# A change to a kernel

A Trainium2 kernel in raw Bass. Each change is traced through the code before it is run; then its result is given, and at the end why.

## The inputs

From the reference program:

~~~python
D_MODEL = 1024
BATCH = 1
SEQ = 256
DEPTH = 2
DEC_BATCH = 8
DEC_SEQ = 1
PAST_LEN = 2048
PAGE_SIZE = 128
MIX_DIM = 2 * D_MODEL
RWKV_DIM = MIX_DIM // 2
RWKV_HEAD = 64
RWKV_HEADS = RWKV_DIM // RWKV_HEAD
DECAY_LORA = 64
AAA_LORA = 64
GATE_LORA = 160
RWKV_PROJ = 3 * RWKV_DIM + DECAY_LORA + AAA_LORA + GATE_LORA
RWKV_GN_EPS = 64e-5
SC_DIM = MIX_DIM // 4
SC_WIDTH = 3
SC_PROJ = 3 * SC_DIM
SSM_DIM = MIX_DIM // 4
SSM_HEADDIM = 64
SSM_HEADS = SSM_DIM // SSM_HEADDIM
SSM_GROUPS = 2
SSM_STATE = 128
SSM_CONV = 4
SSM_CONV_DIM = SSM_DIM + 2 * SSM_GROUPS * SSM_STATE
SSM_PROJ = SSM_DIM + SSM_CONV_DIM + SSM_HEADS
SSD_CHUNK = 128
IN_COLS = RWKV_PROJ + SC_PROJ + SSM_PROJ
D_FF = 2816
NORM_EPS = 1e-6
kernel_name = 'hymba_rwkv7_shortconv_mamba2_macaron_step'
~~~

The reference program's inputs, by name, type and shape:

~~~text
x_prompt: float32 [1, 256, 1024]
x_sample: float32 [8, 1, 1024]
state_rwkv_shift: float32 [2, 8, 3360]
state_rwkv_wkv: float32 [2, 8, 16, 64, 64]
state_sc_buf: float32 [2, 8, 2, 512]
state_ssm_conv: float32 [2, 8, 3, 1024]
state_ssm: float32 [2, 8, 8, 64, 128]
norm_ffn1: float32 [2, 1024]
ffn1_w_in: float32 [2, 1024, 5632]
ffn1_w_out: float32 [2, 2816, 1024]
norm_mix: float32 [2, 1024]
w_in: float32 [2, 1024, 6440]
rwkv_mu: float32 [2, 3360]
rwkv_w0: float32 [2, 1024]
rwkv_w2: float32 [2, 64, 1024]
rwkv_a0: float32 [2, 1024]
rwkv_a2: float32 [2, 64, 1024]
rwkv_g2: float32 [2, 160, 1024]
rwkv_k_k: float32 [2, 1024]
rwkv_k_a: float32 [2, 1024]
rwkv_r_k: float32 [2, 16, 64]
rwkv_ln_w: float32 [2, 1024]
rwkv_ln_b: float32 [2, 1024]
sc_conv_w: float32 [2, 3, 512]
sc_norm: float32 [2, 512]
ssm_conv_w: float32 [2, 4, 1024]
ssm_conv_b: float32 [2, 1024]
ssm_dt_bias: float32 [2, 8]
ssm_A_log: float32 [2, 8]
ssm_D: float32 [2, 8]
ssm_norm: float32 [2, 512]
w_out: float32 [2, 2048, 1024]
norm_ffn2: float32 [2, 1024]
ffn2_w_in: float32 [2, 1024, 5632]
ffn2_w_out: float32 [2, 2816, 1024]
norm_final: float32 [1024]
~~~

## The kernel

This version passes the check below. Parts that the changes do not touch are left out, as marked.

~~~python
from contextlib import ExitStack
import numpy as np
import concourse.bass as bass
from concourse import mybir
F32 = mybir.dt.float32
F32R = mybir.dt.float32r
ALU = mybir.AluOpType
ACT = mybir.ActivationFunctionType
AX = mybir.AxisListType
P = 128
D = 1024
T = 256
NS = 8
# ... lines 14 to 18 left out
HS = 64
RT = 8
# ... lines 21 to 28 left out
C = 64
# ... lines 30 to 34 left out
LEVELS = (2, 4, 8, 16, 32)
# ... lines 36 to 45 left out
def shape_constants():
# ... lines 47 to 54 left out
    parts["eye2"] = (j == k) * 1.0
# ... lines 56 to 69 left out
def head_rows(pe, out, ident, m, rows):
    for o in range(2):
        mm = pe.matmul(out[o * HS:(o + 1) * HS], ident[0:8, 2 * m + o:2 * m + o + 1].to_broadcast([8, HS]), rows, start=True, stop=True)
# ... lines 73 to 92 left out
    def s(self, name):
        if name not in self.named:
            self.named[name] = self.sem(name)
        return self.named[name]
# ... lines 97 to 109 left out
class Stream:
    RING = 4
    def __init__(self, st, kp, pieces, halves, raw_ring=4, on_dve=None, buffers=None, resident=(), made=None):
# ... lines 113 to 123 left out
        self.used = st.sem("half_used")
        self.on_dve = [n % 2 == 1 if on_dve is None else n in on_dve for n in range(len(halves))]
        self.last, self.landed, total = {}, [], [0] * raw_ring
# ... lines 127 to 147 left out
    def split_hi(self, act, n):
# ... lines 149 to 153 left out
        if n >= self.RING:
            act.wait_ge(self.used, n - self.RING + 1)
        act.activation(self.hi[n % self.RING][:, 0:k, 0:w], self._raw(n), ACT.Copy).then_inc(self.hi_ready, 1)
# ... lines 157 to 163 left out
    def product(self, pe, n, out, x_hi, x_lo, start=True, stop=True, ready=None, part=None):
# ... lines 165 to 178 left out
        if k - 1 in part:
            mm.then_inc(self.used, 1)
# ... lines 181 to 197 left out
class Norm(Follower):
# ... lines 199 to 205 left out
    def act_hi(self, act, k):
        if self.x_ready is not None:
            act.wait_ge(self.x_ready, k + 1)
        act.activation(self.h_hi[:, k], self.env.x[:, k], ACT.Copy, scale=self.gain(k)).then_inc(self.hi_done, 1)
# ... lines 210 to 217 left out
    def dve_fold(self, dve):
        dve.wait_ge(self.squared, 1)
        for i, w in enumerate((4, 2, 1)):
            if i:
                dve.wait_ge(self.folded, i)
            dve.tensor_tensor(self.sq[:, 0:w], self.sq[:, 0:w], self.sq[:, w:2 * w], ALU.add).then_inc(self.folded, 1)
# ... lines 224 to 237 left out
class NextInput(Follower):
# ... lines 239 to 244 left out
    def act_hi(self, act, k):
        act.wait_ge(self.x_ready, k + 1)
        act.activation(self.env.in_hi[:, k], self.env.x[:, k], ACT.Copy, scale=self.gain(k)).then_inc(self.hi_done, 1)
# ... lines 248 to 251 left out
    def act_side(self, act):
        act.wait_ge(self.weights_in, 32)
        act.activation(self.env.first_hi[:], self.env.first_raw[0][:, :, 0:P], ACT.Copy).then_inc(self.first_hi_done, 1)
# ... lines 255 to 282 left out
class Ffn:
# ... lines 284 to 299 left out
    def act(self, act):
# ... lines 301 to 307 left out
        def hidden_hi(m):
            act.wait_ge(self.hid_done, m + 1)
            act.activation(g_hi[:, m], hid[:, m % 2], ACT.Copy).then_inc(self.ghi_done, 1)
# ... lines 311 to 329 left out
    def dve(self, dve):
# ... lines 331 to 333 left out
        def gate(m):
            dve.wait_ge(ws.used, base + 2 * m + 1)
# ... lines 336 to 338 left out
        def hidden(m):
            dve.wait_ge(self.silu_done, m + 1)
            dve.wait_ge(ws.used, base + 2 * m + 2)
# ... lines 342 to 361 left out
        for mt in range(KT):
# ... lines 363 to 367 left out
            dve.wait_ge(ws.used, n + 1)
# ... lines 369 to 372 left out
            dve.scalar_tensor_tensor(out=env.x[:, mt], in0=pr[:, mt % 2], scalar=0.5, in1=env.x[:, mt],
                                     op0=ALU.mult, op1=ALU.add).then_inc(self.x_added, 1)
# ... lines 375 to 388 left out
    def pe(self, pe):
        ws, base, env, norm = self.ws, self.base, self.env, self.norm
        g_hi, g_lo = self.buf["hid_hi"], self.buf["hid_lo"]
        for n in range(FFN_IN):
# ... lines 393 to 395 left out
            elif self.bank_free is not None:
# ... lines 397 to 417 left out
class Vectors:
    def __init__(self, st, env, layer, d, place, at):
        self.env = env
        sem = lambda name: st.sem(f"vec_{name}")
        self.rows = place("vector_rows", at, [P, 2, P])
# ... lines 423 to 428 left out
        for which, group in ((0, ROWS_A), (1, ROWS_B)):
            for name, n in group:
# ... lines 431 to 435 left out
                loads.append((self.rows[row:row + full, which, :], src[0:full * P].rearrange("(r f) -> r f", f=P)))
                if full < n:
                    loads.append((self.rows[row + full:row + n, which, 0:RWKV_PROJ - full * P],
# ... lines 439 to 445 left out
    def pool(self, pool):
        pool.memset(self.rows[:], 0.0).then_inc(self.zeroed, 1)
# ... lines 448 to 455 left out
    def pe(self, pe):
        env, ps = self.env, self.env.ps
# ... lines 458 to 460 left out
        pe.transpose(ps[:, 4, 0:P], self.rows[:, 0, :], ident)
        pe.transpose(ps[:, 4, P:P + nb], self.rows[0:nb, 1, :], ident[0:nb, 0:nb])
# ... lines 463 to 471 left out
    def dve(self, dve):
        env, ps = self.env, self.env.ps
# ... lines 474 to 481 left out
        dve.tensor_scalar(env.omu[:], env.col("rwkv_mu", 0, XT), -1.0, 1.0, ALU.mult, ALU.add).then_inc(self.derived, 1)
        dve.tensor_scalar(env.oka[:], env.col("rwkv_k_a", 0, RT), -1.0, 1.0, ALU.mult, ALU.add).then_inc(self.derived, 1)
# ... lines 484 to 546 left out
class Final(Follower):
# ... lines 548 to 553 left out
    def act_hi(self, act, k):
# ... lines 555 to 557 left out
        act.activation(env.fin_x[:, k], env.x[:, k], ACT.Copy, scale=env.gains[:, DEPTH * KT + k:DEPTH * KT + k + 1]).then_inc(self.gained, 1)
    def act_side(self, act):
        act.activation(self.env.fin_rs[:, 3:4], self.env.eps[:, 2:3], ACT.Sqrt).then_inc(self.table, 1)
    def dve_lo(self, dve, k):
# ... lines 562 to 567 left out
        dve.tensor_tensor(env.fin_sum[:], env.fin_sq[:, 0] if k == 1 else env.fin_sum[:], env.fin_sq[:, k], ALU.add).then_inc(self.summed, 1)
# ... lines 569 to 595 left out
    def act_end(self, act):
# ... lines 597 to 602 left out
        act.activation(env.fin_rows[:, 0, :], env.ps[:, 4:6, :].rearrange("p b c -> p (b c)"), ACT.Copy, scale=env.fin_rs[:, 0:1]).then_inc(self.copied, 1)
        act.activation(env.fin_sample_rows[:, 0:512], env.ps[0:NS, 0, :], ACT.Copy, scale=env.fin_rs[0:NS, 2:3]).then_inc(self.copied, 1)
# ... lines 605 to 620 left out
def conv_prompt(dve, s, dst, src, taps, width, done, first=0):
    for j in range(first, width):
# ... lines 623 to 625 left out
        else:
            if j > first:
                dve.wait_ge(s, done)
            dve.scalar_tensor_tensor(out=dst, in0=x, scalar=taps(j), in1=dst, op0=ALU.mult, op1=ALU.add).then_inc(s, 1)
        done += 1
    return done
def conv_sample(dve, s, dst, tmp, srcs, taps):
    wide = lambda a: a.unsqueeze(2).to_broadcast(list(dst.shape))
    dve.tensor_tensor(dst, srcs[0], wide(taps(0)), ALU.mult).then_inc(s, 1)
    done = 1
    for j in range(1, len(srcs)):
        dve.wait_ge(s, done)
        dve.tensor_tensor(tmp, srcs[j], wide(taps(j)), ALU.mult).then_inc(s, 1)
        dve.wait_ge(s, done + 1)
        dve.tensor_tensor(dst, dst, tmp, ALU.add).then_inc(s, 1)
# ... lines 641 to 643 left out
def front_stage(nc, env, mix, layer, d):
    with Stage(nc, f"front{layer}") as st:
        s, ps, at = st.s, env.ps, mix.place
        ident, mean, head = env.const("ident"), env.const("mean"), env.const("head")
        neg = env.const("neg")
        half = (slice(0, HS), slice(HS, P))
        A, B, CB, DB, EB = 3, 4, 5, 6, 7
# ... lines 651 to 676 left out
        outer = at("outer", 45664, [P, NS, P])
# ... lines 678 to 689 left out
        last = mix.last
# ... lines 691 to 708 left out
        with nc.Block() as block:
# ... lines 710 to 781 left out
            def _(act):
                def gates(p):
# ... lines 784 to 798 left out
                    act.activation(mix.g[:, p], ps[:, EB, 0:N], ACT.Copy).then_inc(s("lora_read"), 1)
                def side(act):
# ... lines 801 to 805 left out
                    for slot in range(2, 12):
                        yield slot
                        if slot < 10:
                            i = slot - 2
                            act.wait_ge(evicted, i + 2)
                            act.activation(xa[:, i, 0:T], xbc[:, i, 0:T], ACT.Copy, scale=env.col("ssm_conv_w", i)).then_inc(s("tap0"), 1)
# ... lines 812 to 816 left out
                        if slot == 9:
                            act.wait_ge(s("tok_ps"), 1)
                            act.activation(tok[:], ps[:, A, 0:32].rearrange("p (a h) -> p a h", a=4), ACT.Copy).then_inc(s("tok_in"), 1)
                    yield 13
                    act.wait_ge(s("btok_ps"), 1)
                    act.activation(btok[:].rearrange("p c g n -> p (c g n)"), ps[:, A, :], ACT.Copy).then_inc(s("btok_done"), 1)
# ... lines 823 to 843 left out
                    act.activation(spread[:], ps[:, DB, 0:64].rearrange("p (m e) -> p m e", m=4), ACT.Copy).then_inc(s("spread_in"), 1)
                    for m in range(4):
# ... lines 846 to 848 left out
                        for b in range(NS):
                            act.activation(hst[:, m, b], hst[:, m, b], ACT.Copy, scale=spread[:, m, b:b + 1]).then_inc(s("hst_decayed"), 1)
                    for m in range(4):
# ... lines 852 to 860 left out
                        for b in range(NS):
                            act.activation(outer[:, b], ps[:, B + b // 4, (b % 4) * P:(b % 4 + 1) * P], ACT.Copy,
                                           scale=xs_dt[:, m, b:b + 1]).then_inc(s("outer_in"), 1)
                        if m == 0:
                            act.wait_ge(s("hfin_ps"), 1)
                            act.activation(btok[:].rearrange("p c g n -> p (c g n)"), ps[:, EB, :], ACT.Copy).then_inc(s("hfin_done"), 1)
# ... lines 867 to 878 left out
                    act.activation(sc_rows[:], ps[0:18, A, :], ACT.Copy).then_inc(s("rows_done"), 1)
                    for a in range(2):
                        act.activation(cv_rows[:, a * 512:(a + 1) * 512], ps[0:27, DB + a, :], ACT.Copy).then_inc(s("rows_done"), 1)
# ... lines 882 to 917 left out
                for n, (kind, m) in enumerate(tiles):
                    more.go(n)
                    ws.split_hi(act, base + n + 4)
                    if kind in ("rwkv", "tail"):
                        q, w = order.index(m), P if kind == "rwkv" else 32
                        act.wait_ge(evicted, n + 1)
                        act.activation(mix.xs[0:w, m], prev[0:w, q % 2, 1:1 + N], ACT.Copy,
                                       scale=env.omu[0:w, m:m + 1]).then_inc(kept, 1)
                        act.activation(last[0:w, m], prev[0:w, q % 2, T:T + 9], ACT.Copy).then_inc(last_in, 1)
                more.finish()
            @block.vector
            def _(dve):
                def shift(m):
                    q, w = order.index(m), P if m < XT - 1 else 32
                    dve.wait_ge(kept, q + 1)
                    dve.scalar_tensor_tensor(out=mix.xs[0:w, m, 0:T], in0=prev[0:w, q % 2, 0:T],
                                             scalar=env.col("rwkv_mu", m)[0:w], in1=mix.xs[0:w, m, 0:T],
                                             op0=ALU.mult, op1=ALU.add).then_inc(shifted, 1)
                def shift_samples(m, count):
# ... lines 937 to 939 left out
                    dve.tensor_tensor(mix.xs[:, m:m + count, T:N], mix.xs[:, m:m + count, T:N], env.shift[:, m:m + count],
                                      ALU.add).then_inc(samples, 1)
                def evict(n, kind, m):
                    bank = ps[:, n % 3, 0:N]
                    dve.wait_ge(ws.used, base + n + 1)
# ... lines 945 to 961 left out
                def sample(m):
                    dve.wait_ge(s("outer_in"), NS * (m + 1))
                    dve.wait_ge(s("hst_decayed"), NS * (m + 1))
                    dve.tensor_tensor(hst[:, m], hst[:, m], outer[:], ALU.add).then_inc(s("hst_done"), 1)
                    dve.wait_ge(s("hst_done"), m + 1)
                    dve.wait_ge(s("bc_ps"), 2 * (m // 2) + 2)
                    for h in range(2):
                        crow = ps[:, DB if h else A, :].rearrange("p (b n) -> p b n", n=P)
                        dve.tensor_tensor(outer[:, 4 * h:4 * h + 4], hst[:, m, 4 * h:4 * h + 4], crow, ALU.mult).then_inc(s("smp_c"), 1)
                def sample_out(m):
                    dve.wait_ge(s("smp_c"), 2 * m + 2)
                    dve.tensor_reduce(ym[:, m, T:N], outer[:], AX.X, ALU.add).then_inc(s("smp_sum"), 1)
                    dve.wait_ge(s("smp_sum"), m + 1)
                    dve.scalar_tensor_tensor(out=ym[:, m, T:N], in0=xa[:, m, T:N], scalar=env.dcol[:, m:m + 1],
                                             in1=ym[:, m, T:N], op0=ALU.mult, op1=ALU.add).then_inc(s("smp"), 1)
                def side(dve):
# ... lines 978 to 980 left out
                    dve.tensor_scalar(dt[:], dt[:], env.heads[:, 0:1], None, ALU.add).then_inc(s("dt_step"), 1)
# ... lines 982 to 984 left out
                    for i in range(8):
# ... lines 986 to 990 left out
                        if i == 2:
                            dve.wait_ge(s("dt_act"), 2)
                            dve.scalar_tensor_tensor(out=dt[:], in0=dt[:], scalar=0.0, in1=dv[:], op0=ALU.max,
                                                     op1=ALU.add).then_inc(s("dt_step"), 1)
# ... lines 995 to 997 left out
                            dve.tensor_tensor_scan(cum[:], one_row[:], da[:, 0:T], 0.0, ALU.mult, ALU.add).then_inc(s("cum_done"), 1)
# ... lines 999 to 1001 left out
                    n = conv_sample(dve, s("smp_conv"), xa[:, :, T:N], outer[:, 0, 0:8 * NS].rearrange("p (m b) -> p m b", b=NS),
# ... lines 1003 to 1005 left out
                    dve.tensor_tensor(xa[:, :, T:N], xa[:, :, T:N], env.col("ssm_conv_b", 0, 8).unsqueeze(2).to_broadcast([P, 8, NS]),
                                      ALU.add).then_inc(s("smp_conv"), 1)
# ... lines 1008 to 1013 left out
                    for j in range(4):
                        yield 14 + 2 * j
                        for h in (2 * j, 2 * j + 1):
# ... lines 1017 to 1020 left out
                            dve.scalar_tensor_tensor(out=seg[:, h % 2, 0:T], in0=ps[:, A, c0:c0 + T], scalar=tok[:, 0, h:h + 1],
                                                     in1=neg[:, 0:T], op0=ALU.subtract, op1=ALU.add).then_inc(s("seg_done"), 1)
                            dve.scalar_tensor_tensor(out=seg[:, h % 2, T:384], in0=ps[:, A, c0 + P:c0 + T], scalar=tok[:, 1, h:h + 1],
                                                     in1=neg[:, T:384], op0=ALU.subtract, op1=ALU.add).then_inc(s("seg_done"), 1)
# ... lines 1025 to 1039 left out
                    for m in range(4):
                        dve.scalar_tensor_tensor(out=ym[:, m, 0:T], in0=xa[:, m, 0:T], scalar=env.dcol[:, m:m + 1],
                                                 in1=ps[:, B + m // 2, (m % 2) * T:(m % 2) * T + T], op0=ALU.mult,
                                                 op1=ALU.add).then_inc(s("y_done"), 1)
# ... lines 1044 to 1057 left out
                    for m in range(4):
                        yield 28 + 2 * m + m // 2
                        if m == 3:
                            dve.wait_ge(s("sc_ms"), 1)
                            dve.tensor_scalar(sc_root[:], ps[:, EB, 0:N], D / SC, NORM_EPS, ALU.mult, ALU.add).then_inc(s("sc_read"), 1)
# ... lines 1063 to 1096 left out
                    for g in range(2):
                        dve.wait_ge(s("ssm_ms"), g + 1)
                        dve.tensor_scalar(root[:, g], ps[:, B + g, 0:N], D / 256, NORM_EPS, ALU.mult, ALU.add).then_inc(s("ssm_read"), 1)
                    def cumulate(p):
# ... lines 1101 to 1104 left out
                        dve.tensor_tensor_scan(mix.cum[:, p].rearrange("p c t -> p (c t)"), env.const("scan"),
                                               mix.cum[:, p].rearrange("p c t -> p (c t)"), 0.0, ALU.mult,
                                               ALU.add).then_inc(s("cum_sum"), 1)
# ... lines 1108 to 1178 left out
            def _(pe):
# ... lines 1180 to 1185 left out
                def side(pe):
# ... lines 1187 to 1208 left out
                    for j in range(5):
# ... lines 1210 to 1212 left out
                        elif j < 4:
# ... lines 1214 to 1222 left out
                        for h in (2 * j - 2, 2 * j - 1):
# ... lines 1224 to 1228 left out
                            y = ps[half[h % 2], B + h // 4, (h // 2 % 2) * T:(h // 2 % 2) * T + T]
# ... lines 1230 to 1360 left out
def back_stage(nc, env, mix, layer, d):
    LV, V = len(LEVELS), 5
    KK, DEC, MB, KEY, REC = range(V)
    with Stage(nc, f"back{layer}") as st:
        s, ps, at = st.s, env.ps, mix.place
# ... lines 1366 to 1376 left out
        xt = st.sb("inverse_t", [P, 3, 4, C])
        t1 = st.sb("n_x", [P, 4, C])
# ... lines 1379 to 1383 left out
        vecs, last = mix.vecs, mix.last
# ... lines 1385 to 1391 left out
        rows = st.sb("sample_rows", [P, V, NS, HS])
        prod, outer = st.sb("prod", [P, NS, HS]), st.sb("outer", [P, 2, NS, HS])
        sav = st.sb("sample_sa", [P, NS])
        state, fin = st.sb("sample_wkv", [P, 2, NS, HS]), st.sb("final_state", [C, 2, P])
        r, k, v = mix.xs[:, 0:8], mix.xs[:, 8:16], mix.xs[:, 16:24]
        ident, cau, eye2 = env.const("ident"), env.const("cau2"), env.const("eye2")
        first, levels = env.const("first"), env.const("levels")
        half = (slice(0, C), slice(C, P))
# ... lines 1400 to 1402 left out
        STEPS = 8
        M0, R0, G0, Y0 = 0, P, 2 * P, 3 * P
        def load_row(e, m, n):
            for h in range(2):
                e.dma_start(rows[half[h], n].rearrange("p b j -> p (b j)"),
                            d["row_scratch"][n, 2 * m + h].rearrange("b j -> (b j)").unsqueeze(0).to_broadcast([C, NS * HS])
                            ).then_inc(s(f"row{n}_in"), 16)
        T1B, UB, GB, WB, EB = 0, 1, 3, 5, 6
# ... lines 1411 to 1427 left out
        norm3 = Norm(st, env, "ffn2", lambda k: env.col("norm_ffn2", k), 7, over("ffn2_h_hi", 54912, [P, KT, N], F32R),
                     over("ffn2_h_lo", 63360, [P, KT, N], F32R), over("ffn2_rs", 71808, [P, N]),
                     over("ffn2_squares", 23232, [P, KT, N]), over("ffn2_root", 31680, [P, N]), x_ready=s("x_added"))
        def out_bank_free(pe, n):
            pe.wait_ge(s("x_added"), (3, 4, 5, 1)[n])
        norm4 = NextInput(st, env, layer + 1) if layer + 1 < DEPTH else Final(st, env, d, None)
        ffn = Ffn(st, env, "ffn2", ws, OUT_HALVES, norm3, over, out_bank_free, following=norm4)
        norm4.x_ready = ffn.x_added
        with nc.Block() as block:
            @block.sync
            def _(sp):
                row_mem = d["row_scratch"]
                sp.wait_ge(s("turned"), 2)
                flat = rows[:].rearrange("p v b j -> p (v b j)")
                for n in range(V):
                    sp.dma_start(row_mem[n].rearrange("f b j -> b f j"),
                                 flat[n * NS:(n + 1) * NS, 0:D].rearrange("b (f j) -> b f j", j=HS)).then_inc(s("scratch"), 16)
                for m in range(2):
                    sp.dma_start(state[:, m], sin[m]).then_inc(s(f"state{m}_in"), 16)
                sp.wait_ge(s("scratch"), 16 * V)
                for n in range(V):
                    load_row(sp, 0, n)
                for m in range(RT):
                    if m == 6:
# ... lines 1452 to 1458 stand in the diff
                            sp.wait_ge(s("step"), STEPS * m + used)
                        if m + 1 < RT:
                            load_row(sp, m + 1, n)
                        if n == KEY:
                            sp.wait_ge(s("step"), STEPS * m + 6)
                            sp.dma_start(sout[m], state[:, m % 2]).then_inc(s("stored"), 16)
                    if m + 2 < RT:
                        sp.wait_ge(s("stored"), 16 * (m + 1))
                        sp.dma_start(state[:, m % 2], sin[m + 2]).then_inc(s(f"state{m % 2}_in"), 16)
                for p in range(3, len(pieces)):
                    ws.load(sp, p)
                sp.wait_ge(ws.used, OUT_HALVES)
                if layer + 1 < DEPTH:
                    norm4.sp_weights(sp, d["ffn1_w_in"])
                else:
                    norm4.sp(sp)
                sp.wait_ge(s("stored"), 16 * RT)
            @block.gpsimd
            def _(pool):
                def weigh(p):
                    b4 = p % 4
                    pool.wait_ge(s("pq_done"), 2 * p)
                    if p >= 4:
                        pool.wait_ge(s("transfer_in"), 2 * (p - 3))
# ... lines 1483 to 1491 left out
                def level(p, i):
                    n = LV * p + i
# ... lines 1494 to 1498 left out
                def key_row(m):
                    pool.wait_ge(s(f"row{KEY}_in"), 32 * (m + 1))
                    if m:
                        pool.wait_ge(s("step"), STEPS * (m - 1) + 6)
                    pool.tensor_tensor(outer[:, 1], rows[:, KEY], v[:, m, T:N].unsqueeze(2).to_broadcast([P, NS, HS]),
# ... lines 1504 to 1508 left out
                for g in range(RT + 1):
# ... lines 1510 to 1512 left out
                    if g < RT:
# ... lines 1514 to 1516 left out
                        pool.tensor_tensor(xt[:, g % 3], gm[:, g % 3, :, 0], first[:].unsqueeze(1).to_broadcast([P, 4, C]),
# ... lines 1518 to 1532 left out
                    if g == RT - 1:
                        short_split_lo(3)
                    if g < RT:
                        level(g, 0)
                    if g == RT - 1:
                        ws.split_lo(pool, 0)
                for n in range(4, OUT_HALVES, 2):
                    ws.split_lo(pool, n)
                ffn.pool(pool)
            @block.scalar
            def _(act):
                def decays(p):
                    if p >= 3:
                        act.wait_ge(s("weighed"), 4 * (p - 2))
                    for i, sign in enumerate((-DECAY, DECAY)):
                        act.activation(pq[:, p % 2, i], mix.cum[:, p], ACT.Exp, scale=sign).then_inc(s("pq_done"), 1)
                def tokens(p, part):
                    act.wait_ge(s("tok_ps"), 2 * p + part + 1)
                    if part == 0:
                        act.activation(tok[:, p % 3, 0:2].rearrange("p a c f -> p (a c f)"), ps[:, GB, :], ACT.Copy).then_inc(s("tok_in"), 1)
                    else:
                        act.activation(tok[:, p % 3, 2].rearrange("p c f -> p (c f)"), ps[:, GB + 1, 0:T], ACT.Copy).then_inc(s("tok_in"), 1)
                        act.activation(rw[:, p % 2, :, 1].rearrange("p (h c) f -> p h c f", h=2),
                                       ps[:, GB + 1, T:2 * T].rearrange("p (c h f) -> p h c f", c=2, h=2), ACT.Copy).then_inc(s("tok_in"), 1)
# ... lines 1557 to 1568 stand in the diff
                def uw_copy(p):
                    act.wait_ge(s("uw_ps"), p + 1)
                    act.activation(uw[:].rearrange("p q a f -> p (q a f)"), ps[:, WB, :], ACT.Copy).then_inc(s("uw_in"), 1)
                def state_copy(p, c):
                    n = 4 * p + c
                    act.wait_ge(s("st_ps"), n + 1)
                    act.activation(state_at[:, c], ps[:, EB + c % 2, G0 + c // 2 * C:G0 + c // 2 * C + C], ACT.Copy,
                                   scale=cend[:, p, c:c + 1]).then_inc(s("st_in"), 1)
                def y_copy(p):
                    act.wait_ge(s("y_ps"), p + 1)
                    act.activation(r[:, p, 0:T].rearrange("p (c o t) -> p c o t", c=2, o=2),
                                   ps[:, EB:EB + 2, Y0:Y0 + P].rearrange("p o (c t) -> p c o t", c=2), ACT.Copy).then_inc(s("y_in"), 1)
                def final_copy(p):
                    act.wait_ge(s("fin_ps"), p + 1)
                    if p >= 2:
                        act.wait_ge(s(f"fin{p % 2}_stored"), 16 * (p // 2))
                    act.activation(fin[:, p % 2], ps[0:C, EB, 0:P], ACT.Copy).then_inc(s("fin_in"), 1)
                    act.wait_ge(s("fin_in"), p + 1)
                    act.dma_start(fout[p], fin[:, p % 2].rearrange("i (h j) -> i h j", h=2)).then_inc(s(f"fin{p % 2}_stored"), 16)
                def short_split_hi(q):
                    c = slice(2 * q, 2 * q + 2)
                    if q == 0:
                        act.wait_ge(s("weighed"), 4 * (RT - 1))
                        act.wait_ge(s("short_scaled"), 2 * ST)
                    act.activation(short_hi[:, c], mix.ys[:, c], ACT.Copy).then_inc(s("short_hi"), 1)
# ... lines 1594 to 1598 left out
                def variance(p):
                    act.wait_ge(s("var_ps"), p + 1)
                    act.activation(v[:, p], ps[:, WB, 0:N], ACT.Copy).then_inc(s("var_in"), 1)
# ... lines 1602 to 1605 left out
                def y_split_hi(p):
                    act.wait_ge(s("y_out"), p + 1)
                    act.activation(y_hi[:, p], r[:, p], ACT.Copy).then_inc(s("y_hi"), 1)
                def shift_rows(i):
# ... lines 1610 to 1613 left out
                    act.activation(sh_rows[:, i % 4, 0:w], ps[0:9, SHIFT_BANK[i], 0:w], ACT.Copy).then_inc(s("shift_rows_done"), 1)
# ... lines 1615 to 1621 left out
                for i in range(2):
                    act.activation(rows[0:V * NS].rearrange("p v b j -> p (v b j)")[:, i * 512:(i + 1) * 512],
                                   ps[0:V * NS, UB + i, :], ACT.Copy).then_inc(s("turned"), 1)
                act.activation(cend[:], mix.cum[:, :, :, C], ACT.Exp, scale=-DECAY).then_inc(s("cend"), 1)
                act.wait_ge(s("cend"), 1)
                for g in range(RT + 2):
# ... lines 1628 to 1670 left out
                    if c >= 0:
                        state_copy(c, 0)
                    if 0 <= l < RT:
                        t1_copy(l, 3)
                    if g == 1:
                        shift_rows(5)
                        shift_store(4)
                    if g < RT:
                        tokens(g, 1)
                    if g == RT:
                        ws.split_hi(act, 3)
                    if p >= 0:
                        variance(p)
                    if c >= 0:
                        state_copy(c, 1)
                    if 0 <= l < RT:
                        t1_copy(l, 4)
                        rv_copy(l)
                    if c >= 0:
                        state_copy(c, 2)
                    if g == 0:
                        shift_store(1)
                        shift_store(2)
                    if g == 1:
# ... lines 1695 to 1702 stand in the diff
                    if g == RT - 1:
                        for i in range(4):
                            act.wait_ge(s(f"shift_stored{i}"), 32 if i == 3 else 64)
                        ws.split_hi(act, 0)
                        ws.split_hi(act, 1)
                    if g == RT:
                        y_split_hi(0)
                        y_split_hi(1)
                square(RT - 1)
                for p in range(2, EARLY):
                    y_split_hi(p)
                ws.split_hi(act, 7)
                act.wait_ge(s("var_in"), RT - 1)
                act.activation(v[:, EARLY:RT - 1], v[:, EARLY:RT - 1], ACT.Ln, bias=env.eps[:, 1:2], scale=1.0 / HS).then_inc(s("var_ln"), 1)
                final_copy(RT - 1)
                act.wait_ge(s("var_ps"), RT)
                act.activation(v[:, RT - 1], ps[:, WB, 0:N], ACT.Ln, bias=env.eps[:, 1:2], scale=1.0 / HS).then_inc(s("var_ln"), 1)
                inverse_roots(EARLY, RT, 3)
                ws.split_hi(act, 8)
                for p in range(EARLY, RT):
                    y_split_hi(p)
                for n in range(9, OUT_HALVES + 4):
                    ws.split_hi(act, n)
                    if n >= OUT_HALVES - 3:
                        norm3.act_hi(act, n - (OUT_HALVES - 3))
                norm3.act_hi(act, KT - 1)
                norm3.act_square(act)
                norm3.act_root(act)
                for i in range(2):
                    act.wait_ge(s(f"fin{i}_stored"), 16 * (RT // 2))
                ffn.act(act)
            @block.vector
            def _(dve):
                def mask(p, h):
                    dve.wait_ge(s("g_ps"), p + 1)
                    dve.tensor_tensor(gm[:, p % 3, 2 * h:2 * h + 2].rearrange("p c (a k) t -> p (c a) (k t)", a=2),
                                      ps[:, GB + h, :].rearrange("p (a t) -> p a t", a=4),
                                      cau[:].unsqueeze(1).to_broadcast([P, 4, 2 * C]), ALU.mult).then_inc(s("masked"), 1)
                def start(p):
# ... lines 1742 to 1747 stand in the diff
                        dve.wait_ge(s("u_ps"), (LV - 1) * p + i + 1)
                        if i:
                            dve.wait_ge(s("x_up"), (LV - 1) * p + i)
# ... lines 1751 to 1760 stand in the diff
                    dve.wait_ge(s("transfer_ps"), p + 1)
                    dve.tensor_tensor(by_chunk(carry[:]), banks(M0), eye2.unsqueeze(1).unsqueeze(1).to_broadcast([P, 2, 2, C]),
                                      ALU.add).then_inc(s("transfer_in"), 1)
                    dve.tensor_tensor(by_chunk(read[:]), banks(R0), by_chunk(a_r(p)[:, 1].rearrange("p (c t) -> p c t", t=C)),
                                      ALU.add).then_inc(s("transfer_in"), 1)
                wide = lambda a: a.unsqueeze(2).to_broadcast([P, NS, HS])
                def step(m, i):
                    st0, n = state[:, m % 2], STEPS * m + i
                    if n:
                        dve.wait_ge(s("step"), n)
                    if i == 0:
                        dve.wait_ge(s(f"state{m % 2}_in"), 16 * (m // 2 + 1))
                        dve.wait_ge(s(f"row{KK}_in"), 32 * (m + 1))
                        op = dve.tensor_tensor(prod[:], st0, rows[:, KK], ALU.mult)
                    elif i == 1:
                        op = dve.tensor_reduce(sav[:], prod[:], AX.X, ALU.add)
                    elif i == 2:
                        dve.wait_ge(s(f"row{DEC}_in"), 32 * (m + 1))
# ... lines 1779 to 1787 stand in the diff
                    elif i == 6:
                        dve.wait_ge(s(f"row{REC}_in"), 32 * (m + 1))
                        op = dve.tensor_tensor(prod[:], st0, rows[:, REC], ALU.mult)
                    else:
                        op = dve.tensor_reduce(r[:, m, T:N], prod[:], AX.X, ALU.add)
                    op.then_inc(s("step"), 1)
                def centre(p):
                    dve.wait_ge(s("mean_ps"), p + 1)
                    dve.scalar_tensor_tensor(out=dev[:, p], in0=ps[:, WB, 0:N], scalar=-1.0 / HS, in1=r[:, p],
                                             op0=ALU.mult, op1=ALU.add).then_inc(s("dev_done"), 1)
                def gated(p):
                    dve.wait_ge(s("dev_done"), p + 1)
                    dve.wait_ge(s("bonus_gated"), p + 1)
                    dve.scalar_tensor_tensor(out=mix.g[:, p], in0=dev[:, p], scalar=env.col("rwkv_ln_w", p), in1=mix.g[:, p],
                                             op0=ALU.mult, op1=ALU.mult).then_inc(s("dev_gated"), 1)
                def normed(p):
                    dve.wait_ge(s("rstd"), 1 if p < EARLY else 2)
                    dve.wait_ge(s("dev_gated"), p + 1)
                    dve.tensor_tensor(mix.g[:, p], mix.g[:, p], rstd[:, p], ALU.mult).then_inc(s("normed"), 1)
                    dve.wait_ge(s("normed"), p + 1)
                    dve.wait_ge(s("dev_sq"), p + 1)
                    dve.tensor_tensor(r[:, p], mix.g[:, p], mix.bonus[:, p], ALU.add).then_inc(s("y_out"), 1)
                def y_split_lo(p):
                    dve.wait_ge(s("y_hi"), p + 1)
                    dve.tensor_tensor(y_lo[:, p], r[:, p], y_hi[:, p].bitcast(F32), ALU.subtract).then_inc(s("y_lo"), 1)
                for g in range(RT + 2):
# ... lines 1814 to 1839 left out
                    if g < 4:
                        for m in (2 * g, 2 * g + 1):
                            dve.scalar_tensor_tensor(out=mix.bonus[:, m], in0=mix.bonus[:, m], scalar=env.col("rwkv_ln_b", m),
                                                     in1=mix.g[:, m], op0=ALU.add, op1=ALU.mult).then_inc(s("bonus_gated"), 1)
# ... lines 1844 to 1873 left out
                for mt in range(KT):
# ... lines 1875 to 1878 left out
                    dve.wait_ge(ws.used, KT + mt + 1)
                    dve.tensor_tensor(env.x[:, mt], ps[:, OUT_BANK[mt], 0:N], env.x[:, mt], ALU.add).then_inc(s("x_added"), 1)
# ... lines 1881 to 1888 left out
            def _(pe):
                def turn(p, part):
                    pe.wait_ge(s("masked"), 2 * p + 1 + part)
                    src = [b_k(p)[:, 0], b_k(p)[:, 1]] if part == 0 else [v[:, p], a_r(p)[:, 0]]
                    for i, x0 in enumerate(src):
                        for cp in range(2):
                            at = (2 * i + cp) * P
                            mm = pe.transpose(ps[:, GB + part, at:at + P], x0[:, cp * P:(cp + 1) * P], ident)
                    mm.then_inc(s("tok_ps"), 1)
                def gram(p):
                    if p:
                        pe.wait_ge(s("weighed"), 4 * p)
                        pe.wait_ge(s("tok_in"), 3 * p)
                    for cp in range(2):
                        for a in range(2):
                            at = (2 * cp + a) * 2 * C
                            for o in range(2):
                                c = slice((2 * cp + o) * C, (2 * cp + o + 1) * C)
                                for h in range(2):
                                    f = half[h]
                                    mm = pe.matmul(ps[half[o], GB + h, at:at + 2 * C], b_k(p)[f, a, c], a_r(p)[f, :, c],
                                                   start=True, stop=True)
                    mm.then_inc(s("g_ps"), 1)
                def blocks(at, left, right):
                    for q in range(4):
# ... lines 1914 to 1927 stand in the diff
                    if i:
                        pe.wait_ge(s("x_up"), (LV - 1) * p + i)
# ... lines 1930 to 1935 stand in the diff
                    pe.wait_ge(s("t1_in"), n + 1)
                    if n:
# ... lines 1938 to 1944 stand in the diff
                    pe.wait_ge(s("masked"), 2 * p + 2)
                    pe.wait_ge(s("tok_in"), 3 * p + 2)
                    if p:
                        pe.wait_ge(s("uw_in"), p)
                    if p >= 2:
                        pe.wait_ge(s("var_in"), p - 1)
                    for q in range(4):
                        for w in half:
                            mm = pe.matmul(ps[w, WB, q * C:(q + 1) * C], gm[w, p % 3, q, 2], tok[w, p % 3, 2, q % 2, half[q // 2]],
                                           start=True, stop=True)
                    mm.then_inc(s("rv_ps"), 1)
                def solve(p):
                    pe.wait_ge(s("xt_up"), LV * (p + 1))
                    pe.wait_ge(s("rv_in"), p + 1)
                    pe.wait_ge(s("tok_in"), 3 * p + 3)
                    for q in range(4):
                        for w in half:
                            mm = pe.matmul(ps[w, WB, q * P:(q + 1) * P], xt[w, p % 3, q],
                                           rw[w, p % 2, q].rearrange("p a f -> p (a f)"), start=True, stop=True)
                    mm.then_inc(s("uw_ps"), 1)
                def blocks_of():
                    for cp in range(2):
                        for o in range(2):
                            for h in range(2):
                                yield cp, o, half[o], 2 * h + cp, half[h]
# ... lines 1970 to 2003 left out
                def chunk(p, c):
                    bank, at = EB + c % 2, c // 2 * C
                    pe.wait_ge(s("st_in"), 4 * p + c)
                    for f in half:
# ... lines 2008 to 2011 left out
                    for f in half:
# ... lines 2013 to 2029 left out
                def short(mt, part=None):
# ... lines 2031 to 2034 left out
                    if mt == 2:
                        pe.wait_ge(s("t1_in"), LV * RT)
                        pe.wait_ge(s("xt_up"), LV * RT)
# ... lines 2038 to 2050 left out
                for m in range(RT):
                    mm = pe.transpose(ps[0:V * NS, UB + m // 4, m % 4 * P:m % 4 * P + P],
                                      vecs[:, m].rearrange("p v b -> p (v b)"), ident)
                mm.then_inc(s("vecs_ps"), 1)
                for g in range(RT + 2):
# ... lines 2056 to 2097 left out
                        level_u(l, 2)
                    if c >= 0:
                        own_states(c)
                    if g == 1:
                        shift_turn(5)
                        shift_turn(6)
                    if 0 <= l < RT:
                        level_t1(l, 3)
                    if g < RT:
                        turn(g, 1)
                    if p >= 0:
                        variance_of(p)
                    if 0 <= l < RT:
                        level_u(l, 3)
                    if c >= 0:
                        chunk(c, 1)
                    if 0 <= l < RT:
                        level_t1(l, 4)
                        gv(l)
                    if g == RT + 1:
                        short(4, range(0, 3))
                    if c >= 0:
                        chunk(c, 2)
                    if g == RT + 1:
# ... lines 2122 to 2129 stand in the diff
                mean_of(RT - 1)
                short(5)
                variance_of(RT - 1)
                turn_final(RT - 1)
                short(6)
                short(7)
                def ready(j):
                    pe.wait_ge(s("y_hi"), j + 1)
                    pe.wait_ge(s("y_lo"), j + 1)
                for mt in range(KT):
                    ws.product(pe, KT + mt, ps[:, OUT_BANK[mt], 0:N], y_hi, y_lo, start=False, stop=True,
                               ready=ready if mt == 0 else None)
                ffn.pe(pe)
OUTS = {
    "y_prompt": (1, T, D), "y_sample": (NS, 1, D),
    "p_shift": (DEPTH, 1, RWKV_PROJ), "p_wkv": (DEPTH, 1, 16, HS, HS), "p_sc": (DEPTH, 1, 2, SC),
    "p_conv": (DEPTH, 1, 3, D), "p_ssm": (DEPTH, 1, 8, HS, P),
    "s_shift": (DEPTH, NS, RWKV_PROJ), "s_wkv": (DEPTH, NS, 16, HS, HS), "s_sc": (DEPTH, NS, 2, SC),
    "s_conv": (DEPTH, NS, 3, D), "s_ssm": (DEPTH, NS, 8, HS, P),
}
def trunk(nc, d):
    with ExitStack() as ctx:
        def sb(name, shape, dt=F32):
            return ctx.enter_context(nc.sbuf_tensor(name, shape, dt))
# ... lines 2154 to 2166 left out
        env.ps = ctx.enter_context(nc.psum_tensor("ps", [P, 8, 512], F32))
# ... lines 2168 to 2202 left out
~~~

## The check

Each version is built for the chip and then run in the instruction-level simulator with its race detector on. The run must end, and the outputs must be finite and agree with the reference within bounds. A version can fail by a data race, a semaphore race, a deadlock, NaN or inf, wrong values, a read of memory that it has not written, or a refusal by the build. The simulator fills memory that was never written with NaN and refuses most reads of bytes that still belong to an earlier tile.

## Change 1, to the kernel above

~~~diff
--- before.py
+++ after.py
@@ -1452,7 +1452,7 @@
                         sp.wait_ge(s("weighed"), 4 * (RT - 1))
                         for p in range(3):
                             ws.load(sp, p)
-                    for n, used in ((KK, 1), (DEC, 3), (MB, 4), (KEY, 0), (REC, 7)):
+                    for n, used in ((KK, 1), (DEC, 3), (MB, 5), (KEY, 0), (REC, 7)):
                         if n == KEY:
                             sp.wait_ge(s("key_row_used"), m + 1)
                         else:
@@ -1557,12 +1557,11 @@
                 def t1_copy(p, i):
                     n = LV * p + i
                     act.wait_ge(s("t1_ps"), n + 1)
-                    if n:
-                        act.wait_ge(s("ut_ps"), n)
+                    if i:
+                        act.wait_ge(s("u_ps"), (LV - 1) * p + i)
+                    elif p:
+                        act.wait_ge(s("ut_ps"), p)
                     act.activation(t1[:].rearrange("p q t -> p (q t)"), ps[:, T1B, 0:4 * C], ACT.Copy).then_inc(s("t1_in"), 1)
-                def x_copy(p):
-                    act.wait_ge(s("x_ps"), p + 1)
-                    act.activation(x[:, p % 2].rearrange("p q t -> p (q t)"), ps[:, T1B, 0:4 * C], ACT.Copy).then_inc(s("x_in"), 1)
                 def rv_copy(p):
                     act.wait_ge(s("rv_ps"), p + 1)
                     act.activation(rw[:, p % 2, :, 0], ps[:, WB, 0:4 * C].rearrange("p (q f) -> p q f", q=4), ACT.Copy).then_inc(s("rv_in"), 1)
@@ -1695,8 +1694,6 @@
                         shift_rows(6)
                         shift_store(5)
                         shift_store(6)
-                    if g < RT:
-                        x_copy(g)
                     if c >= 0:
                         state_copy(c, 3)
                         y_copy(c)
@@ -1742,6 +1739,8 @@
                     dve.wait_ge(s("first_done"), p + 1)
                     dve.tensor_tensor(xt[:, p % 3], xt[:, p % 3], eye2.unsqueeze(1).to_broadcast([P, 4, C]),
                                       ALU.add).then_inc(s("start"), 1)
+                    dve.wait_ge(s("start"), p + 1)
+                    dve.transpose(x[:, p % 2].rearrange("p q t -> p (q t)"), xt[:, p % 3].rearrange("p q t -> p (q t)")).then_inc(s("x_in"), 1)
                 def update(p, i):
                     four = lambda b: ps[:, b, 0:4 * C].rearrange("p (q t) -> p q t", q=4)
                     if i < LV - 1:
@@ -1751,10 +1750,12 @@
                         else:
                             dve.wait_ge(s("x_in"), p + 1)
                         dve.tensor_tensor(x[:, p % 2], x[:, p % 2], four(UB), ALU.add).then_inc(s("x_up"), 1)
-                    dve.wait_ge(s("ut_ps"), LV * p + i + 1)
-                    if i:
+                        dve.wait_ge(s("x_up"), (LV - 1) * p + i + 1)
+                        dve.transpose(xt[:, p % 3].rearrange("p q t -> p (q t)"), x[:, p % 2].rearrange("p q t -> p (q t)")).then_inc(s("xt_up"), 1)
+                    else:
+                        dve.wait_ge(s("ut_ps"), p + 1)
                         dve.wait_ge(s("xt_up"), LV * p + i)
-                    dve.tensor_tensor(xt[:, p % 3], xt[:, p % 3], four(UB + 1), ALU.add).then_inc(s("xt_up"), 1)
+                        dve.tensor_tensor(xt[:, p % 3], xt[:, p % 3], four(UB + 1), ALU.add).then_inc(s("xt_up"), 1)
                 def transfer(p):
                     by_chunk = lambda a: a.rearrange("p (c o) t -> p o c t", o=2)
                     banks = lambda c0: ps[:, EB:EB + 2, c0:c0 + P].rearrange("p o (c t) -> p o c t", c=2)
@@ -1779,9 +1780,13 @@
                         op = dve.tensor_tensor(st0, st0, rows[:, DEC], ALU.mult)
                     elif i == 3:
                         dve.wait_ge(s(f"row{MB}_in"), 32 * (m + 1))
-                        op = dve.tensor_tensor(outer[:, 0], rows[:, MB], wide(sav[:]), ALU.mult)
+                        for b in range(NS // 2):
+                            op = dve.scalar_tensor_tensor(out=st0[:, b], in0=rows[:, MB, b], scalar=sav[:, b:b + 1], in1=st0[:, b],
+                                                          op0=ALU.mult, op1=ALU.add)
                     elif i == 4:
-                        op = dve.tensor_tensor(st0, st0, outer[:, 0], ALU.add)
+                        for b in range(NS // 2, NS):
+                            op = dve.scalar_tensor_tensor(out=st0[:, b], in0=rows[:, MB, b], scalar=sav[:, b:b + 1], in1=st0[:, b],
+                                                          op0=ALU.mult, op1=ALU.add)
                     elif i == 5:
                         dve.wait_ge(s("key_row_used"), m + 1)
                         op = dve.tensor_tensor(st0, st0, outer[:, 1], ALU.add)
@@ -1914,14 +1919,6 @@
                         for w in half:
                             mm = pe.matmul(ps[w, at, q * C:(q + 1) * C], left[w, q], right[w, q], start=True, stop=True)
                     return mm
-                def turn_x(p):
-                    pe.wait_ge(s("start"), p + 1)
-                    if p:
-                        pe.wait_ge(s("t1_in"), LV * p)
-                    for q in range(4):
-                        for w in half:
-                            mm = pe.matmul(ps[w, T1B, q * C:(q + 1) * C], xt[w, p % 3, q], eye2[w], start=True, stop=True)
-                    mm.then_inc(s("x_ps"), 1)
                 def level_t1(p, i):
                     n = LV * p + i
                     pe.wait_ge(s("lev_done"), n + 1)
@@ -1930,6 +1927,8 @@
                         pe.wait_ge(s("t1_in"), n)
                     else:
                         pe.wait_ge(s("x_in"), p + 1)
+                        if n:
+                            pe.wait_ge(s("t1_in"), n)
                     blocks(T1B, lev[:, n % 2], x[:, p % 2]).then_inc(s("t1_ps"), 1)
                 def level_u(p, i):
                     n = LV * p + i
@@ -1938,7 +1937,8 @@
                         pe.wait_ge(s("xt_up"), n)
                     if i < LV - 1:
                         blocks(UB, xt[:, p % 3], t1[:]).then_inc(s("u_ps"), 1)
-                    blocks(UB + 1, t1[:], xt[:, p % 3]).then_inc(s("ut_ps"), 1)
+                    else:
+                        blocks(UB + 1, t1[:], xt[:, p % 3]).then_inc(s("ut_ps"), 1)
                 def gv(p):
                     if p == 0:
                         pe.wait_ge(s("shift_rows_done"), 1)
@@ -2122,8 +2122,6 @@
                         short(4, range(3, 6))
                     if 0 <= l < RT:
                         level_u(l, 4)
-                    if g < RT:
-                        turn_x(g)
                     if c >= 0:
                         chunk(c, 3)
                 short(4, range(6, 8))
~~~

### Trace

**Step 1. The hunks in order.**
- sync: the MB row reload waits for `step` 8m+5, not 8m+4.
- ACT `t1_copy`: its wait on `ut_ps` n becomes `u_ps` 4p+i for i>0, or `ut_ps` p for i=0. `x_copy` and its call are removed.
- DVE `start`: waits on its own `start`, then transposes xt[p%3] into x[p%2] and increments `x_in`.
- DVE `update`: for i<4, xt is now a DVE transpose of x. Only i=4 adds bank UB+1.
- DVE `step`: i=3 does samples 0..3 and i=4 does 4..7, with `scalar_tensor_tensor` straight into st0. outer[:,0] is dropped.
- PE: `turn_x` and `x_ps` go. `level_t1` at i=0 waits for `t1_in` n. `level_u` writes UB and `u_ps` for i<4, or UB+1 and `ut_ps` for i=4.

**Step 2. Does a DVE transpose give the transpose of a 64x64 block?** The Trainium skill's Vector engine page says that the DVE transposes only 32x32 blocks, each independently. The operand is [128, 256]: each (half, q) block is 64x64, made of four 32x32 blocks. The two off-diagonal ones would stay in place, which is wrong unless both are zero.

LEVELS is (2, 4, 8, 16, 32). `start` adds eye2 to gm·first, which is the inverse for 2x2 blocks. Level 0 merges to 4, level 1 to 8, level 2 to 16 and level 3 to 32. The transposes run after `start` and after i=0..3, so x has at most 32-wide diagonal blocks, aligned at partitions 0, 32, 64, 96 and at columns that are multiples of 32. The off-diagonal blocks hold zeros. Level 4 makes the 64-wide block, and there the code keeps `four(UB + 1)` from `t1.T @ xt`. The trick stops at exactly the right level. It rests on `first` and the level masks being block-confined. Their definitions are left out, but the level sizes fit that form.

**Step 3. Is the algebra unchanged?** T1 = lev.T·x and U = xt.T·T1, with x += U. The old xt update was T1.T·xt = U.T, so xt = x.T held throughout. The transpose of the updated x is that value. At i=4 xt holds the transpose after i=3 and T1 is from level 4, so the final xt is right. x is not updated at i=4, as before.

**Step 4. Counts.** `xt_up` gets four transposes and one add per p, so 5p+5 for `solve` and 40 for `short`. `x_up` is 4 per p and `u_ps` 4 per p. `ut_ps` is now 1 per p.
- p=0: `t1_copy(0,0)` waits only for `t1_ps` 1. i=1 waits for `u_ps` 1, from `level_u(0,0)`. i=4 waits for `u_ps` 4, from `level_u(0,3)`.
- p=3: i=0 waits for `ut_ps` 3, the `level_u(2,4)` increment. i=2 waits for `u_ps` 14, from `level_u(3,1)`.
- p=7: i=4 waits for `u_ps` 32, from `level_u(7,3)`. The DVE add waits for `ut_ps` 8 and `xt_up` 39.

Each is the last PE reader of t1. No printed line still names `x_ps` or uses `ut_ps` with an LV count. Left-out lines cannot be judged.

**Step 5. Same-engine hazards on x and xt.** In `start`, the transpose follows `dve.wait_ge(s("start"), p + 1)`. In `update(p,i)` the transpose follows the `x_up` 4p+i+1 wait.

Could the x add at i+1 overtake the transpose at i that reads x? It waits for `u_ps` 4p+i+2. That comes from `level_u(p,i+1)`, which waited for `xt_up` 5p+i+1, the transpose at i. The chain also orders the successive xt writes. At i=0 the add waits for `x_in`.

Does the transpose overwrite xt while PE reads it? `level_u(p,i)` reads xt only for the `u_ps` product when i<4, and DVE waited for that. At i=4 PE reads xt for UB+1 and DVE waits for `ut_ps` p+1.

**Step 6. Reuse of x[p%2].** `start(p)` now writes it from DVE, with no wait on PE printed there. Its last PE reader is `level_t1(p-2,4)`. The position of `start` in the DVE loop is left out. PE's loop runs `turn(g, ·)` beside `level_t1(l, ·)`, and ACT's old `x_copy(g)` gave x(g) for l=g-1's next turn, so update(p-2,4) falls in trip p-1, before `start(p)` in trip p. That update waits for `ut_ps` p-1, which PE issues after `level_t1(p-2,4)`, and matmuls complete in program order. It closes for p=2 (ut_ps 1) and p=7 (ut_ps 6).

**Step 7. PSUM banks.** T1B: `level_t1(p,0)` with p>0 has the added `t1_in` 5p wait, which replaces the one in `turn_x`. For p=0, `turn_x(0)` waited only for `start`, earlier in PE order, and `x_in` now implies `start`, so no protection of bank 0 is lost. UB: `level_u` waits for `xt_up` n, which follows the `x_up` read of UB. At p=0, i=0 its `t1_in` wait comes after the ACT `turned` reads of UB and UB+1 in ACT order. UB+1 is written once per p, after `xt_up` 5p+4, past the previous read at 5p.

**Step 8. First read of xt by PE.** `level_u(0,0)` has n=0, so no `xt_up` wait. PE already passed `x_in` 1 in `level_t1(0,0)`, which follows the completed `start` write. Closed.

**Step 9. The sample steps.** Operands: st0[:, b] and rows[:, MB, b] are [128, 64], and sav[:, b:b+1] is a [128, 1] pointer scalar, all starting at partition 0. The form (in0·scalar)+in1 equals the old product and sum. In-place elementwise access is aligned with itself.

Only the fourth op of each group increments `step`. Are the first three covered? The samples are disjoint, so nothing within a group depends on another op. The Vector queue is strict FIFO and the next op does not start until the pipe empties, so the fourth's completion stands for the earlier ones. Step 5 waits for 8m+5, then reads all of st0.

sync's MB reload at 8m+5 waits until i=4 has read samples 4..7. With the old 4 this would race. At m=0 the count is 5 and at m=6 it is 53. The `KEY` wait after it needs `key_row_used` m+1, which does not depend on the MB reload of m+1. No cycle forms. `sout[m]` still waits for 8m+6. Pool uses only outer[:,1].

**Step 10. Deadlock over the removed ACT work.** DVE `start(g)` waits for Pool's `first_done` as before, and its own wait meets its own increment. PE `level_t1(l,0)` needs `x_in` from DVE trip l, which is earlier than any `update(l, ·)`. ACT's new waits are on PE products issued before the matching `t1_ps`. Nothing waits forward.

**Step 11. Weighing.** The riskiest new access is the blockwise transpose of 64-wide blocks, closed by `if i < LV - 1:` with LEVELS ending in 32. Next is the x[p%2] write in `start`, closed by `dve.wait_ge(s("ut_ps"), p + 1)` in the earlier `update`. Remaining doubt lies in how the race check treats three vector writes without increments, and in left-out waits. The forecast is a pass.

Verdict before the run: it passes the check (chance of passing: 80 in 100).

### Result

The version passed the check.

## Why change 1 passed

A near version failed with a data race:

~~~text
RaceCondition: Single-core race (core 0)
READ(back0_sample_rows) without proper synchronization with prior op WRITE(back0_sample_rows) that updates back0_row2_in to 48, but this READ only waited on back0_row2_in >= 32 since its last clear or decrement (2 increments before that are not counted). The prior op is SDMA packets on HWDGE queue of SP (qSPDynamicHW) engines 0,1,2,3,4,5,6,7,8,9,10,11,12,13,14,15 (#122 on engine 0).
[cut]
~~~

From that version to this one (the hunks that bear on the fault; 8 others are left out):

~~~diff
--- before.py
+++ after.py
@@ -1453,5 +1453,5 @@
                         for p in range(3):
                             ws.load(sp, p)
-                    for n, used in ((KK, 1), (DEC, 3), (MB, 4), (KEY, 0), (REC, 7)):
+                    for n, used in ((KK, 1), (DEC, 3), (MB, 5), (KEY, 0), (REC, 7)):
                         if n == KEY:
                             sp.wait_ge(s("key_row_used"), m + 1)
~~~

The place where this version could most easily have broken is the refill of `rows[:, MB]`. Step i=3 now reads samples 0 to 3 of that row and step i=4 reads samples 4 to 7, straight into `st0`. The row is therefore still in use when `step` reaches 8m+4. The line that keeps it right is `(MB, 5)`: sync waits for 8m+5, which the last operation of i=4 increments, before `load_row(sp, m + 1, n)` overwrites the row.

The near version has the same split but `(MB, 4)`. At m=0 its wait is met at 4, after samples 0 to 3 only. The refill, whose first DMA takes `back0_row2_in` from 32 to 48 (row 2 is `MB`), then runs beside the reads of samples 4 to 7, which waited only for 32. The message names exactly that write and that read; that the reader is the i=4 group at m=0 follows from the code.

The deciding rule, from the code and the message, is that a row may be refilled only after a wait that covers its last reader, here the wait for the count which that reader increments. The block transposes also hold: the Trainium skill's Vector engine page gives 32x32 blocks, and `if i < LV - 1:` leaves the 64-wide level to `four(UB + 1)`.

The trace in hindsight. The forecast was right. Step 9 decided it: it found the reload at 8m+5 and said that with the old 4 "this would race", which the near version's run shows. One statement there is too strong: "the next op does not start until the pipe empties". The Vector engine page adds that a next operation that is not held starts earlier. The disjoint samples and the in-order queue carry the argument instead. Steps 2, 6 and 10 rested on left-out lines: the masks and `first`, and the place of `start` in the DVE loop. The pass settles, for the checker, the doubts of step 11 about three writes without increments and about unseen waits; the chip was not run.

To carry over. When a change moves or spreads the reads of a DMA-refilled buffer over later steps, recount the value the refill waits for against the last step that reads it. For a vector transpose of blocks wider than 32, check that the off-diagonal 32x32 blocks are zero at each use.
